# A change to a kernel

A Trainium2 kernel in Tile for eight cores. Each change is traced through the code before it is run; then its result is given, and at the end why.

## The inputs

From the reference program:

~~~python
D_MODEL = 1024
BATCH = 1
SEQ = 1024
DEPTH = 1
DA_HEADS = 4
DA_QK_DIM = 64
DA_V_DIM = 2 * DA_QK_DIM
DA_QK_WIDTH = DA_HEADS * 2 * DA_QK_DIM
DA_WIDTH = DA_HEADS * DA_V_DIM
DN_HEADS = 4
DN_K_DIM = 128
DN_V_DIM = 128
DN_WIDTH = DN_HEADS * DN_V_DIM
DN_QKV_WIDTH = DN_HEADS * (2 * DN_K_DIM + DN_V_DIM)
CONV_WIDTH = 4
CHUNK = 64
MIX_WIDTH = DA_WIDTH + DN_WIDTH
D_FF = 4 * D_MODEL
Q_BLOCK = 128
EPS = 1e-6
IN_WIDTH = 2 * DA_QK_WIDTH + DA_WIDTH + DN_QKV_WIDTH + DN_WIDTH + 2 * DN_HEADS
SPLIT_1 = DA_QK_WIDTH
SPLIT_2 = SPLIT_1 + DA_QK_WIDTH
SPLIT_3 = SPLIT_2 + DA_WIDTH
SPLIT_4 = SPLIT_3 + DN_QKV_WIDTH
SPLIT_5 = SPLIT_4 + DN_WIDTH
SPLIT_6 = SPLIT_5 + DN_HEADS
kernel_name = "hymba_diffattn_gdn_sqrelu"
_drawn_inputs = setup_float32
def setup_float32(seed: int = 0) -> dict:
    key = jax.random.key(0)
    ks = jax.random.split(key, 20)
    f32 = jnp.float32
    nrm = lambda k, shape, s: jax.random.normal(k, shape, f32) * s
    dt = jnp.exp(jax.random.uniform(ks[12], (DEPTH, DN_HEADS), f32, math.log(1e-3), math.log(1e-1)))
    return {
        "x": jax.random.normal(ks[0], (BATCH, SEQ, D_MODEL), f32),
        "norm1_w": 1.0 + nrm(ks[1], (DEPTH, D_MODEL), 0.02),
        "w_in": nrm(ks[2], (DEPTH, D_MODEL, IN_WIDTH), D_MODEL ** -0.5),
        "lambda_q1": nrm(ks[3], (DEPTH, DA_QK_DIM), 0.1),
        "lambda_k1": nrm(ks[4], (DEPTH, DA_QK_DIM), 0.1),
        "lambda_q2": nrm(ks[5], (DEPTH, DA_QK_DIM), 0.1),
        "lambda_k2": nrm(ks[6], (DEPTH, DA_QK_DIM), 0.1),
        "q_norm_w": 1.0 + nrm(ks[7], (DEPTH, DA_QK_DIM), 0.02),
        "k_norm_w": 1.0 + nrm(ks[8], (DEPTH, DA_QK_DIM), 0.02),
        "da_out_norm_w": 1.0 + nrm(ks[9], (DEPTH, DA_V_DIM), 0.02),
        "conv_w": nrm(ks[10], (DEPTH, CONV_WIDTH, DN_QKV_WIDTH), CONV_WIDTH ** -0.5),
        "A_log": jnp.log(jax.random.uniform(ks[11], (DEPTH, DN_HEADS), f32, 1.0, 16.0)),
        "dt_bias": dt + jnp.log(-jnp.expm1(-dt)),
        "dn_out_norm_w": 1.0 + nrm(ks[13], (DEPTH, DN_V_DIM), 0.02),
        "w_out": nrm(ks[14], (DEPTH, MIX_WIDTH, D_MODEL), MIX_WIDTH ** -0.5),
        "norm2_w": 1.0 + nrm(ks[15], (DEPTH, D_MODEL), 0.02),
        "w_up": nrm(ks[16], (DEPTH, D_MODEL, D_FF), D_MODEL ** -0.5),
        "w_down": nrm(ks[17], (DEPTH, D_FF, D_MODEL), D_FF ** -0.5),
    }
def setup_float32(seed=0):
    import zlib
    import numpy as np
    out = dict(_drawn_inputs(seed))
    spreads = {}
    factors = {'lambda_q1': 4.156,
     'lambda_k1': 3.019,
     'lambda_q2': 8.0,
     'q_norm_w': 5.334,
     'k_norm_w': 5.876,
     'da_out_norm_w': 5.063,
     'dn_out_norm_w': 7.342,
     'norm2_w': 3.504}
    for name, (base, spread) in spreads.items():
        noise = np.random.default_rng([zlib.crc32(name.encode()), seed]).standard_normal(out[name].shape)
        drawn = base * np.exp(spread * noise) if base else spread * noise
        out[name] = __import__('jax').numpy.asarray(drawn.astype(out[name].dtype))
    for name, factor in factors.items():
        out[name] = (out[name] * factor).astype(out[name].dtype)
    return out
def setup_inputs():
    return {k: jnp.asarray(v).astype(jnp.bfloat16) for k, v in setup_float32(0).items()}
~~~

## The kernel

This version passes the check below. Parts that the changes do not touch are left out, as marked.

~~~python
import numpy as np
import ml_dtypes
from concourse import mybir
import concourse.bass as bass
BF = mybir.dt.bfloat16
F32 = mybir.dt.float32
F16 = mybir.dt.float16
A = mybir.AluOpType
AF = mybir.ActivationFunctionType
X = mybir.AxisListType.X
EPS = 1e-6
NEG = -1e30
# ... lines 13 to 15 left out
def _consts():
    p = np.arange(128)[:, None]
    f = np.arange(128)[None, :]
    h = {"ident": (p == f)}
    h["m1"] = -((f == p + 1) & (p % 2 == 0)).astype(np.float32)
# ... lines 21 to 23 left out
    b = {"ident": (p == f)}
    b["mnq"] = np.where(f >= p, 0.0, NEG)
    b["causal"] = np.where(f <= p, 0.0, NEG)
# ... lines 27 to 30 left out
    cf = np.concatenate([(p <= f), np.ones((128, 128))], 1).astype(np.float32)
    return list(h), cat(h).astype(np.float16), list(b), cat(b).astype(ml_dtypes.bfloat16), cf
def kernel(tc, ins, outs):
    nc = tc.nc
    V, S, G, T = nc.vector, nc.scalar, nc.gpsimd, nc.tensor
    pid = nc.partition_id()
    off = pid * 128 + (pid // 4) * 1024
    hd = pid % 4
    x = ins["x"][0]
    win = ins["w_in"][0]
    out = outs[0][0]
    groups = [list(range(8))]
    hn, ch_np, bn, cb_np, cf_np = _consts()
    with tc.sbuf_pool(name="main", bufs=1) as sb:
# ... lines 45 to 47 left out
        pre_cm = tc.sbuf_pool(name="pre", bufs=1)
        mid = mid_cm.__enter__()
        pre = pre_cm.__enter__()
        xo = mid.tile([128, 1024], BF, name="xo")
        nc.sync.dma_start(out=xo[:], in_=x[bass.ds(pid * 128, 128), :])
        chh = mid.tile([128, ch_np.shape[1]], F16, name="chh")
        cht = nc.inline_tensor(ch_np, name="cht")
        cb = mid.tile([128, cb_np.shape[1]], BF, name="cb")
        cbt = nc.inline_tensor(cb_np, name="cbt")
        cf = mid.tile([128, 256], F32, name="cf")
        pa = sb.tile([20, 128], BF, name="pa")
        pb = sb.tile([12, 128], BF, name="pb")
        wab = sb.tile([128, 8, 8], BF, name="wab")
        adt = sb.tile([128, 2, 4], BF, name="adt")
        lamv = pre.tile([128, 4, 64], BF, name="lamv")
        w = pre.tile([128, 8, 3, 128], BF, name="w")
        S.dma_start(out=pa[0:8, :], in_=ins["norm1_w"][0].rearrange("(k p) -> k p", p=128))
        S.dma_start(out=wab[:], in_=win[:, 3584:3592].rearrange("(k p) c -> p k c", p=128))
        S.dma_start(out=adt[:, 0, :], in_=ins["A_log"][0:1, :].to_broadcast([128, 4]))
        S.dma_start(out=adt[:, 1, :], in_=ins["dt_bias"][0:1, :].to_broadcast([128, 4]))
        nc.sync.dma_start(out=cb[:, 0:128], in_=cbt[:, 0:128])
# ... lines 69 to 79 stand in the diff
        for c in range(2):
            nc.sync.dma_start(out=pb[10:11, c * 64:(c + 1) * 64], in_=ins["q_norm_w"][0:1, :])
            nc.sync.dma_start(out=pb[11:12, c * 64:(c + 1) * 64], in_=ins["k_norm_w"][0:1, :])
        for i, n in enumerate(("lambda_q1", "lambda_k1", "lambda_q2", "lambda_k2")):
            nc.sync.dma_start(out=lamv[:, i, :], in_=ins[n][0:1, :].to_broadcast([128, 64]))
        H = {n: chh[:, i * 128:(i + 1) * 128] for i, n in enumerate(hn)}
        C = {n: cb[:, i * 128:(i + 1) * 128] for i, n in enumerate(bn)}
        ident, identB = H["ident"], C["ident"]
        triF, onesF = cf[:, 0:128], cf[:, 128:256]
        levels = (2, 4, 8, 16, 32, 64)
        D2 = pre.tile([128, 1024], F16, name="D2")
        E2 = pre.tile([128, 1024], F16, name="E2")
        br = pre.tile([128, 1024], F16, name="br")
        sca = pre.tile([128, 4, 8], F32, name="sca")
        gp = pre.tile([128, 2, 8], BF, name="gp")
        ng = pre.tile([128, 3, 8], F32, name="ng")
# ... lines 96 to 101 stand in the diff
        gown = sb.tile([128, 8], F32, name="gown")
        gall = pre.tile([128, 8, 8], F32, name="gall")
        snd = sb.tile([128, 8, 128], BF, name="snd")
        rcv = sb.tile([128, 8, 128], BF, name="rcv")
        par = sb.tile([128, 20], F32, name="par")
        prb = sb.tile([128, 12], F32, name="prb")
        n1, n2, onw, qkw = par[:, 0:8], prb[:, 0:8], prb[:, 8:10], prb[:, 10:12]
        epsc = sb.tile([128, 2], F32, name="epsc")
        V.memset(epsc[:, 0:1], EPS)
        V.memset(epsc[:, 1:2], 1.0)
        P = pre.tile([128, 3, 1027], F16, name="P")
# ... lines 113 to 116 left out
        S.preload_act_table_set("natural_log_exp_and_others")
        with tc.sbuf_pool(name="fr", bufs=1) as wk, tc.psum_pool(name="frp", bufs=1) as ps:
            w16 = wk.tile([128, 8, 384], F16, name="w16")
            wrm = wk.tile([128, 512], BF, name="wrm")
            V.memset(wrm[:], 0.0)
            wps = ps.tile([128, 512], F32, name="wps", tag="pp", bufs=6)
# ... lines 123 to 128 left out
            S.activation(jk[:], xo[:], AF.Square, accum_out=ss[:])
            S.activation(ss[:], ss[:], AF.Ln, bias=epsc[:, 0:1], scale=1.0 / 1024)
            S.activation(ss[:], ss[:], AF.Exp, scale=-0.5)
            pap = ps.tile([128, 20], F32, name="pap", tag="tiny", bufs=1)
# ... lines 133 to 135 left out
            V.tensor_tensor(wab2[:], wab[:], n1.unsqueeze(2).to_broadcast([128, 8, 8]), A.mult)
            xs_ = wk.tile([128, 1024], F16, name="xs_")
            V.tensor_scalar(xs_[:], xo[:], ss[:], None, A.mult)
            tp = ps.tile([128, 8, 128], F16, name="tp", tag="xtp", bufs=1)
            for k in range(8):
                T.transpose(tp[:, k, :], xs_[:, k * 128:(k + 1) * 128], ident)
            for q in range(4):
                if q % 2 == 0:
                    V.tensor_copy(mine[:, 2 * q:2 * q + 2, :], tp[:, 2 * q:2 * q + 2, :])
                else:
                    S.copy(mine[:, 2 * q:2 * q + 2, :], tp[:, 2 * q:2 * q + 2, :])
            ab = ps.tile([128, 8], F32, name="ab", tag="tiny", bufs=1)
# ... lines 148 to 155 stand in the diff
            sp = wk.tile([128, 8], F32, name="sp")
            V.scalar_tensor_tensor(sp[:], xs[:], -1.0, xs[:], A.mult, A.min)
            S.activation(sp[:], sp[:], AF.Exp)
            S.activation(sp[:], sp[:], AF.Ln, bias=epsc[:, 1:2])
            eA = wk.tile([128, 4], F32, name="eA")
# ... lines 161 to 168 stand in the diff
                    incs.append(cc.remote_dma_broadcast_einops(
# ... lines 170 to 176 stand in the diff
                cc.wait_inc(cc.sems[2], incs[2], acquire=[xq[2][:]])
                cc.wait_inc(cc.sems[3], incs[3], acquire=[xq[3][:]])
            G.tensor_copy(wz[0:1, 0, 0:2], xq[3][0:1, 0, 0, 0:2])
            nc.sync.dma_start(out=wz[:], in_=win[:, 3072:3584].rearrange("(k p) c -> p k c", p=128))
            for e in range(2):
                nc.sync.dma_start(out=wo[:, 4 * e:4 * e + 4, :], in_=ins["w_out"][0][512 * e:512 * e + 512, :].rearrange("(k p) c -> p k c", p=128))
            for e in range(NWU):
                nc.sync.dma_start(out=wu[:, :, 512 * e:512 * e + 512], in_=ins["w_up"][0][:, 512 * e:512 * e + 512].rearrange("(k p) c -> p k c", p=128))
# ... lines 185 to 192 stand in the diff
                pp[c] = ps.tile([128, 512], F32, name="pp", tag="pp", bufs=6)
            def pmm(q, js):
                for (j, hf) in js:
# ... lines 196 to 203 stand in the diff
            V.tensor_copy(sp1[:], gall[:, :, bass.ds(hd + 4, 1)])
            V.tensor_copy(gp[:, 0, :], g[:])
            V.tensor_tensor(gp[:, 1, :], g[:], gp[:, 0, :], A.subtract)
            V.tensor_tensor(g[:], gp[:, 0, :], gp[:, 1, :], A.add)
            S.activation(sca[:, 0, :], sp1[:], AF.Exp, scale=-1.0)
            V.tensor_copy(b16[:], sca[:, 0, :])
            cum = ps.tile([128, 2, 8], F32, name="cum", tag="tiny", bufs=1)
            T.matmul(cum[:, 0, :], triF, g[:], start=True, stop=True)
            T.matmul(cum[:, 1, :], onesF, g[:], start=True, stop=True)
            gc = wk.tile([128, 2, 8], F32, name="gc")
            V.tensor_copy(gc[:], cum[:])
            V.tensor_scalar(ng[:, 0, :], gc[:, 0, :], -1.0, None, A.mult)
# ... lines 216 to 221 stand in the diff
            T.matmul(pbp[:], pb[:], identB[0:12, 0:12], start=True, stop=True)
            V.tensor_copy(prb[:], pbp[:])
            for n, c in enumerate(jh):
                pmm(3, [c])
                j, hf = c
                dst = P[:, j, 3 + hf * 512:3 + (hf + 1) * 512]
                if n % 2 == 0:
                    S.copy(dst, pp[c][:])
                else:
                    V.tensor_copy(dst, pp[c][:])
        ms_cm.__exit__(None, None, None)
        ms_cm = tc.manual_schedule(engines={mybir.EngineType.Activation})
        ms_cm.__enter__()
# ... lines 235 to 241 stand in the diff
                qkf = wk.tile([128, 2], F32, name="qkf")
                qT = wk.tile([128, 1024], F16, name="qT")
                kT = wk.tile([128, 1024], F16, name="kT")
                vt = wk.tile([128, 8, 128], F16, name="vt")
                def qknorm(j, hf, dst):
                    hs = slice(hf * 512, (hf + 1) * 512)
                    Pj = P[:, j, 3 + hf * 512:515 + hf * 512]
                    sq = wk.tile([128, 512], BF, name="sq", tag="sq", bufs=2)
                    V.tensor_tensor(sq[:], Pj, Pj, A.mult)
                    sm = bank("sm")
                    T.matmul(sm[:], C["bones"], sq[:], start=True, stop=True)
                    rf = wk.tile([128, 512], F32, name="rf", tag="rf", bufs=2)
                    S.activation(rf[:], sm[:], AF.Ln, bias=epsc[:, 0:1], scale=1.0 / 64)
                    S.activation(rf[:], rf[:], AF.Exp, scale=-0.5)
                    def fin_():
# ... lines 257 to 263 stand in the diff
                    V.tensor_copy(vt[:, 4 * hf:4 * hf + 4, :], pv[:])
                V.tensor_scalar(qkf[:, 0:1], qkw[:, 0:1], 0.125, None, A.mult)
                V.tensor_copy(qkf[:, 1:2], qkw[:, 1:2])
                f1 = qknorm(1, 0, kT)
                f2 = qknorm(1, 1, kT)
                f1()
                f3 = qknorm(0, 1, qT)
                f2()
                vtrans(0)
                f3()
                vtrans(1)
                for i in range(2):
                    V.tensor_tensor(lt[:, i, :], lamv[:, 2 * i, :], lamv[:, 2 * i + 1, :], A.mult)
                V.tensor_reduce(ls[:], lt[:], X, A.add)
                S.activation(ls[:], ls[:], AF.Exp)
                V.memset(sgn[:, 0:1], 1.0)
                V.tensor_tensor(sgn[:, 1:2], ls[:, 1:2], ls[:, 0:1], A.subtract)
                V.tensor_scalar(sgn[:, 1:2], sgn[:, 1:2], -0.2, None, A.add)
                def scores(i):
                    sl = slice(i * 128, (i + 1) * 128)
                    n = (i + 1) * 128
# ... lines 285 to 301 stand in the diff
                    V.reciprocal(li[:], li[:])
# ... lines 303 to 309 stand in the diff
                        ap_ = bank("ap_")
# ... lines 311 to 320 stand in the diff
                    for j in range(i + 1):
                        T.matmul(o, aT[:, j * 128:(j + 1) * 128], vt[:, j, :], start=(j == 0), stop=(j == i))
                    os_ = wk.tile([128, 128], F32, name="os_", tag="os", bufs=2)
                    om = wk.tile([128, 1], F32, name="om", tag="om", bufs=2)
                    S.activation(os_[:], o, AF.Square, accum_out=om[:])
                    S.activation(om[:], om[:], AF.Ln, bias=epsc[:, 0:1], scale=1.0 / 128)
                    S.activation(om[:], om[:], AF.Exp, scale=-0.5)
                    V.tensor_scalar(snd[:, i, :], o, om[:], None, A.mult)
                order = [7, 6, 5, 4, 3, 2, 1, 0]
                sv = {}
                av = {}
                for t in range(10):
                    if t < 8:
                        sv[t] = scores(order[t])
                    if t == 0:
                        qknorm(0, 0, qT)()
# ... lines 337 to 340 left out
        with cond.Else():
            with tc.sbuf_pool(name="dn", bufs=1) as wk, tc.psum_pool(name="dnp", bufs=1) as ps:
                def bank(name, dt=F32, w_=512):
                    return ps.tile([128, w_], dt, name=name, tag="bk", bufs=7)
                def bc4(ap):
                    return ap.unsqueeze(1).to_broadcast([128, 4, 128])
                def v4(ap):
                    return ap.rearrange("p (a b) -> p a b", a=4)
                def pick(ap, s, hi):
                    return ap.rearrange("p (a t s) -> p a t s", t=2, s=s)[:, :, hi, :]
                S.preload_act_table_set("exp_and_others")
                mhalf = wk.tile([128, 1], F32, name="mhalf")
                V.memset(mhalf[:], -0.5)
                hat = wk.tile([128, 3, 1024], F16, name="hat")
                qh, kh, vh = hat[:, 0, :], hat[:, 1, :], hat[:, 2, :]
                qn = wk.tile([128, 1024], F16, name="qn")
                kn = wk.tile([128, 1024], F16, name="kn")
                kb = wk.tile([128, 1024], F16, name="kb")
                uw = wk.tile([128, 8, 256], F16, name="uw")
                QKT = wk.tile([128, 8, 128], F16, name="QKT")
# ... lines 361 to 366 stand in the diff
                        T.matmul(cp[:], cwd[:, 4 * j + t, :], P[:, j, hf * 512 + t:hf * 512 + t + 512], start=(t == 0), stop=(t == 3))
                    th = wk.tile([128, 512], F32, name="th", tag="th", bufs=2)
                    S.activation(th[:], cp[:], AF.Tanh)
                    V.scalar_tensor_tensor(hat[:, j, hf * 512:(hf + 1) * 512], th[:], 1.0, cp[:], A.add, A.mult)
                def decay(b):
                    R2 = bank("R2")
                    for i in range(4):
                        for q in range(2):
# ... lines 375 to 396 stand in the diff
                    rs = wk.tile([128, 4], F32, name="rs", tag="rs", bufs=2)
                    V.tensor_scalar(rs[:], s2[:], EPS, 1.0 if j == 1 else 128.0, A.add, A.mult)
                    rr = wk.tile([128, 4], F16, name="rr", tag="rr", bufs=4)
                    G.tensor_tensor(rr[:], rs[:], mhalf[:].to_broadcast([128, 4]), A.pow)
                    return rr
                def nrm2(b, j, rr):
                    bs = slice(b * 512, (b + 1) * 512)
                    nb = bank("nb")
                    for i in range(4):
                        T.matmul(nb[:, i * 128:(i + 1) * 128], rr[:, i:i + 1].to_broadcast([128, 128]), ident, start=True, stop=True)
                    V.tensor_tensor((kn if j == 1 else qn)[:, bs], hat[:, j, bs], nb[:], A.mult)
                    if j == 1:
                        V.tensor_tensor(kb[:, bs], kn[:, bs], br[:, bs], A.mult)
                st_ = {}
                ls_ = [slice(i * 128, (i + 1) * 128) for i in range(4)]
                css = [[slice((4 * b + i) * 128, (4 * b + i + 1) * 128) for i in range(4)] for b in range(2)]
                def build_k(b):
                    bs = slice(b * 512, (b + 1) * 512)
                    KK = bank("KK")
                    for i in range(4):
# ... lines 417 to 434 stand in the diff
                def build_q(b):
                    qg = st_[b][4]
                    bs = slice(b * 512, (b + 1) * 512)
                    QK = bank("QK")
                    for i in range(4):
# ... lines 440 to 462 stand in the diff
                    Xp = bank("Xp", w_=256)
                    for i in range(4):
                        T.matmul(Xp[:, i * 64:(i + 1) * 64], Ls[s][:, ls_[i]], pick(tm[:, ls_[i]], s, 0), start=True, stop=True)
                    S.copy(pick(xf, s, 0), Xp[:].rearrange("p (a s) -> p a s", s=s))
                def lev_t(b, s):
                    Ls, tt, tm, rhs, qg = st_[b]
                    xf = Xf[s][:, b, :]
                    if s < 64:
                        Tm = bank("Tm", w_=256)
                        for i in range(4):
                            T.matmul(Tm[:, i * 64:(i + 1) * 64], tt[:, ls_[i]], pick(xf[:, ls_[i]], s, 0), start=True, stop=True)
                    Tn = bank("Tn", w_=256)
                    for i in range(4):
                        T.matmul(Tn[:, i * 64:(i + 1) * 64], xf[:, ls_[i]], pick(tt[:, ls_[i]], s, 1), start=True, stop=True)
                    if s < 64:
                        lo = pick(tm[:], s, 0)
                        V.tensor_tensor(lo, Tm[:].rearrange("p (a s) -> p a s", s=s), lo, A.add)
                    up = pick(tt[:], s, 1)
                    V.tensor_tensor(up, Tn[:].rearrange("p (a s) -> p a s", s=s), up, A.add)
                def solve(b):
                    Ls, tt, tm, rhs, qg = st_[b]
                    ch = [4 * b + i for i in range(4)]
                    ls_ = [slice(i * 128, (i + 1) * 128) for i in range(4)]
                    for hp in range(2):
                        up = bank("up")
                        for q in range(2):
                            i = 2 * hp + q
                            T.matmul(up[:, q * 256:(q + 1) * 256], tt[:, ls_[i]], rhs[:, i, :], start=True, stop=True)
                        dst = uw[:, 4 * b + 2 * hp:4 * b + 2 * hp + 2, :].rearrange("p a b -> p (a b)")
                        if hp == 0:
                            S.copy(dst, up[:])
                        else:
# ... lines 495 to 507 stand in the diff
                    sp_[n] = bank("sp_", w_=128)
                    T.matmul(sp_[n][:], kdec[:, n, :], uw[:, n, 0:128], start=True, stop=(n == 0), skip_group_check=True)
                def scan_s(n):
                    st = state[0]
                    if n > 0:
                        T.matmul(sp_[n][:], AT[:, n, :], st[:], start=False, stop=True, skip_group_check=True)
                    new = wk.tile([128, 128], F16, name="st", tag="st", bufs=9)
                    V.tensor_copy(new[:], sp_[n][:])
                    state[0] = new
                    return st
                def outp(n, st):
                    op = bank("op", w_=128)
                    T.matmul(op[:], QKT[:, n, :], uw[:, n, 0:128], start=True, stop=(n == 0))
                    if n > 0:
                        T.matmul(op[:], Qe[:, n, :], st[:], start=False, stop=True)
                    os_ = wk.tile([128, 128], F32, name="os_", tag="os", bufs=2)
                    om = wk.tile([128, 1], F32, name="om", tag="om", bufs=4)
                    S.activation(os_[:], op[:], AF.Square, accum_out=om[:])
                    S.activation(om[:], om[:], AF.Ln, bias=epsc[:, 0:1], scale=1.0 / 128)
                    S.activation(om[:], om[:], AF.Exp, scale=-0.5)
                    def fin_():
                        V.tensor_scalar(snd[:, n, :], op[:], om[:], None, A.mult)
                    return fin_
# ... lines 531 to 585 stand in the diff
                scan_u(1)
                st0 = scan_s(0)
                st1 = scan_s(1)
                o0 = outp(0, st0)
                scan_u(2)
                st2 = scan_s(2)
                solve(1)
                o0()
                o1 = outp(1, st1)
# ... lines 595 to 623 left out
        G.tensor_copy(wu2[0:1, 0, 0:2], rcv[0:1, 0, 0:2])
# ... lines 625 to 630 left out
        with tc.sbuf_pool(name="tl", bufs=1) as wk, tc.psum_pool(name="tlp", bufs=1) as ps:
            zp = ps.tile([128, 512], F32, name="zp", tag="bk", bufs=4)
            for k in range(8):
                T.matmul(zp[:], xob[:, k, :], wz[:, k, :], start=(k == 0), stop=(k == 7))
            wp = ps.tile([128, 512], F32, name="wp", tag="bk", bufs=4)
# ... lines 636 to 640 left out
            V.tensor_tensor(mx[:], rcv[:, 4:8, :], sz[:], A.mult)
            onf = wk.tile([128, 2], F32, name="onf")
            V.tensor_scalar(onf[:, 0:1], onw[:, 0:1], 0.8, None, A.mult)
            V.tensor_copy(onf[:, 1:2], onw[:, 1:2])
            mT = wk.tile([128, 8, 128], BF, name="mT")
            for hf in range(2):
                mp = ps.tile([128, 4, 128], BF, name="mp", tag="tp", bufs=2)
                for i in range(4):
                    T.transpose(mp[:, i, :], (rcv[:, i, :] if hf == 0 else mx[:, i, :]), C["ident"])
                V.tensor_scalar(mT[:, 4 * hf:4 * hf + 4, :], mp[:], onf[:, hf:hf + 1], None, A.mult)
# ... lines 651 to 655 left out
            for hf in range(2):
                hs = slice(hf * 512, (hf + 1) * 512)
                yp = ps.tile([128, 512], F32, name="yp", tag="bk", bufs=4)
                for k in range(8):
                    T.matmul(yp[:], mT[:, k, :], wo[:, k, hs], start=(k == 0), stop=(k == 7))
                V.tensor_tensor(x1[:, hs], yp[:], xo[:, hs], A.add)
                S.copy(x1b[:, hs], x1[:, hs])
                S.activation(u[:, 0:4, :].rearrange("p a b -> p (a b)"), x1[:, hs], AF.Square, accum_out=ssx[:, hf:hf + 1])
                hp = ps.tile([128, 4, 128], BF, name="hp", tag="tp", bufs=2)
                for i in range(4):
                    T.transpose(hp[:, i, :], x1b[:, hf * 512 + i * 128:hf * 512 + (i + 1) * 128], C["ident"])
                V.tensor_tensor(h2[:, 4 * hf:4 * hf + 4, :], hp[:], n2[:, 4 * hf:4 * hf + 4].unsqueeze(2).to_broadcast([128, 4, 128]), A.mult)
            r2s = wk.tile([128, 1], F32, name="r2s")
            V.tensor_tensor(r2s[:], ssx[:, 0:1], ssx[:, 1:2], A.add)
            V.tensor_scalar(r2s[:], r2s[:], 1.0 / 1024, EPS, A.mult, A.add)
            V.reciprocal(r2s[:], r2s[:])
            for m in range(8):
                upp = ps.tile([128, 4, 128], F32, name="upp", tag="bk", bufs=4)
# ... lines 674 to 679 left out
                V.tensor_tensor(u[:, 4 * m:4 * m + 4, :], rl[:], rl[:], A.mult)
            fin = wk.tile([128, 4, 256], BF, name="fin")
            allo = wk.tile([128, 4, 8, 256], BF, name="allo")
            for c in range(4):
                dp = ps.tile([128, 256], F32, name="dp", tag="dp", bufs=2)
                for k in range(32):
                    T.matmul(dp[:], u[:, k, :], wd[:, k, 256 * c:256 * c + 256], start=(k == 0), stop=(k == 31))
                V.scalar_tensor_tensor(fin[:, c, :], dp[:], r2s[:], x1[:, 256 * c:256 * c + 256], A.mult, A.add)
# ... lines 688 to 695 left out
~~~

## The check

Each version is built for the chip and then run in the instruction-level simulator with its race detector on. The run must end, and the outputs must be finite and agree with the reference within bounds. A version can fail by a data race, a semaphore race, a deadlock, NaN or inf, wrong values, a read of memory that it has not written, or a refusal by the build. The simulator fills memory that was never written with NaN and refuses most reads of bytes that still belong to an earlier tile. Tile gives a tile its slot at its first write; tiles of one tag take their slots in the order in which the code first writes them, while other ready work may be reordered; a deadlock over slots is found when the kernel is built.

## Change 1, to the kernel above

~~~diff
--- before.py
+++ after.py
@@ -69,11 +69,8 @@
         nc.sync.dma_start(out=chh[:, 0:128], in_=cht[:, 0:128])
         for j in range(3):
             nc.sync.dma_start(out=pa[8 + 4 * j:12 + 4 * j, :], in_=ins["conv_w"][0][:, bass.ds(hd * 128 + j * 512, 128)])
-        for j in (1, 0, 2):
+        for j in (1, 0):
             nc.sync.dma_start(out=w[:, :, j, :], in_=win[:, bass.ds(off + j * 512, 128)].rearrange("(k p) c -> p k c", p=128))
-        nc.sync.dma_start(out=cf[:], in_=nc.inline_tensor(cf_np, name="cft")[:, :])
-        nc.sync.dma_start(out=cb[:, 128:], in_=cbt[:, 128:])
-        nc.sync.dma_start(out=chh[:, 128:], in_=cht[:, 128:])
         nc.sync.dma_start(out=pb[0:8, :], in_=ins["norm2_w"][0].rearrange("(k p) -> k p", p=128))
         nc.sync.dma_start(out=pb[8:9, :], in_=ins["da_out_norm_w"][0:1, :])
         nc.sync.dma_start(out=pb[9:10, :], in_=ins["dn_out_norm_w"][0:1, :])
@@ -96,6 +93,7 @@
         b16 = pre.tile([128, 8], F16, name="b16")
         cwd = pre.tile([128, 12, 128], F16, name="cwd")
         Xf = {s: pre.tile([128, 2, 512], F16, name="Xf%d" % s) for s in levels}
+        Ls_ = {s: pre.tile([128, 2, 512], F16, name="Ls%d" % s) for s in levels}
         xob = mid.tile([128, 8, 128], BF, name="xob")
         mine = mid.tile([128, 8, 128], F16, name="mine")
         xq = [pre.tile([128, 8, 2, 128], F16, name="xq%d" % q) for q in range(4)]
@@ -148,8 +146,9 @@
             for k in range(8):
                 T.matmul(ab[:], mine[:, k, :], wab2[:, k, :], start=(k == 0), stop=(k == 7))
             warm(8)
-            V.tensor_scalar(w16[:, 0, :], w[:, 0].rearrange("p a b -> p (a b)"), n1[:, 0:1], None, A.mult)
-            V.tensor_scalar(w16[:, 1, :], w[:, 1].rearrange("p a b -> p (a b)"), n1[:, 1:2], None, A.mult)
+            wf = w[:].rearrange("p k a b -> p k (a b)")
+            def fold(k, c0, c1):
+                V.tensor_scalar(w16[:, k, c0:c1], wf[:, k, c0:c1], n1[:, k:k + 1], None, A.mult)
             xs = wk.tile([128, 8], F32, name="xs")
             V.tensor_tensor(xs[:, 0:4], ab[:, 0:4], adt[:, 1, :], A.add)
             V.tensor_scalar(xs[:, 4:8], ab[:, 4:8], -1.0, None, A.mult)
@@ -161,8 +160,13 @@
             S.activation(eA[:], adt[:, 0, :], AF.Exp)
             V.scalar_tensor_tensor(gown[:], xs[:], 0.0, sp[:], A.max, A.add)
             V.scalar_tensor_tensor(gown[:, 0:4], gown[:, 0:4], -1.0, eA[:], A.mult, A.mult)
-            for k in range(2, 8):
-                V.tensor_scalar(w16[:, k, :], w[:, k].rearrange("p a b -> p (a b)"), n1[:, k:k + 1], None, A.mult)
+            for k in range(8):
+                fold(k, 0, 256)
+            for k in range(8):
+                fold(k, 256, 384)
+            for s in levels:
+                V.memset(Xf[s][:], 0.0)
+                V.memset(Ls_[s][:], 0.0)
             with tc.collective(replica_groups=groups, shared_outs=[t[:] for t in xq] + [gall[:]], sems=5) as cc:
                 incs = []
                 for q in range(4):
@@ -170,7 +174,11 @@
                         xq[q][:].rearrange("p r k f -> p r (k f)"), mine[:, 2 * q:2 * q + 2, :].rearrange("p k f -> p (k f)"),
                         remote_sem=cc.sems[q], repeat="R p f -> S p R f"))
                     if q == 1:
+                        G.dma_start(out=w[:, :, 2, :], in_=win[:, bass.ds(off + 1024, 128)].rearrange("(k p) c -> p k c", p=128))
                         incg = cc.remote_dma_broadcast_einops(gall[:], gown[:], remote_sem=cc.sems[4], repeat="R p f -> S p R f")
+                G.dma_start(out=cf[:], in_=nc.inline_tensor(cf_np, name="cft")[:, :])
+                G.dma_start(out=cb[:, 128:], in_=cbt[:, 128:])
+                G.dma_start(out=chh[:, 128:], in_=cht[:, 128:])
                 cc.wait_inc(cc.sems[0], incs[0], acquire=[xq[0][:]])
                 cc.wait_inc(cc.sems[1], incs[1], acquire=[xq[1][:]])
                 cc.wait_inc(cc.sems[4], incg, acquire=[gall[:]])
@@ -185,8 +193,6 @@
             for t in range(12):
                 G.tensor_scalar(cwd[:, t, :], ident, par[:, 8 + t:9 + t], 0.5, A.mult, A.mult)
             G.tensor_tensor(xob[:], mine[:], n1.unsqueeze(2).to_broadcast([128, 8, 128]), A.mult)
-            for s in levels:
-                G.memset(Xf[s][:], 0.0)
             jh = [(1, 0), (1, 1), (0, 0), (0, 1), (2, 0), (2, 1)]
             pp = {jh[0]: wps}
             for c in jh[1:]:
@@ -196,8 +202,10 @@
                     for k in range(2):
                         T.matmul(pp[j, hf][:], w16[:, 2 * q + k, j * 128:(j + 1) * 128], xq[q][:, 4 * hf:4 * hf + 4, k, :],
                                  start=(q == 0 and k == 0), stop=(q == 3 and k == 1))
-            pmm(0, jh)
-            pmm(1, jh)
+            pmm(0, jh[:4])
+            pmm(1, jh[:4])
+            pmm(0, jh[4:])
+            pmm(1, jh[4:])
             g = wk.tile([128, 8], F32, name="g")
             sp1 = wk.tile([128, 8], F32, name="sp1")
             V.tensor_copy(g[:], gall[:, :, bass.ds(hd, 1)])
@@ -216,6 +224,7 @@
             V.tensor_tensor(ng[:, 1, :], gc[:, 0, :], sp1[:], A.subtract)
             V.tensor_tensor(ng[:, 2, :], gc[:, 1, :], gc[:, 0, :], A.subtract)
             S.activation(sca[:, 1:3, :], ng[:, 1:3, :], AF.Exp)
+            V.tensor_scalar(sca[:, 1, :], sca[:, 1, :], -1.0, None, A.mult)
             S.activation(sca[:, 3, :], gc[:, 1, :], AF.Exp)
             pmm(2, jh)
             pbp = ps.tile([128, 12], F32, name="pbp", tag="tiny", bufs=1)
@@ -235,7 +244,7 @@
         with tc.If(pid < 4) as cond:
             with tc.sbuf_pool(name="at", bufs=1) as wk, tc.psum_pool(name="atp", bufs=1) as ps:
                 def bank(name, dt=F32, w_=512):
-                    return ps.tile([128, w_], dt, name=name, tag="bk", bufs=4)
+                    return ps.tile([128, w_], dt, name=name, tag="bk", bufs=2)
                 lt = wk.tile([128, 2, 64], F32, name="lt")
                 ls = wk.tile([128, 2], F32, name="ls")
                 sgn = wk.tile([128, 2], F32, name="sgn")
@@ -257,7 +266,7 @@
                         V.scalar_tensor_tensor(dst[:, hs], Pj, qkf[:, j:j + 1], rf[:], A.mult, A.mult)
                     return fin_
                 def vtrans(hf):
-                    pv = ps.tile([128, 4, 128], F16, name="pv", tag="bk", bufs=4)
+                    pv = ps.tile([128, 4, 128], F16, name="pv", tag="bk", bufs=2)
                     for q in range(4):
                         i = 4 * hf + q
                         T.transpose(pv[:, q, :], P[:, 2, 3 + i * 128:131 + i * 128], ident)
@@ -285,17 +294,16 @@
                     nm = wk.tile([128, 2], F32, name="nm", tag="nm", bufs=3)
                     li = wk.tile([128, 2], F32, name="li", tag="li", bufs=3)
                     pr = wk.tile([128, 2, 1024], F16, name="pr", tag="pr", bufs=3)
+                    sc = [ps.tile([128, 1024], F32, name="sc", tag="sc", bufs=3) for c in range(2)]
+                    for b in range(0, n, 512):
+                        e = min(n, b + 512)
+                        for c in range(2):
+                            cs = slice(c * 64, (c + 1) * 64)
+                            T.matmul(sc[c][:, b:e], qT[cs, sl], kT[cs, b:e], start=True, stop=e < n)
                     for c in range(2):
-                        cs = slice(c * 64, (c + 1) * 64)
-                        sc = ps.tile([128, 1024], F32, name="sc", tag="sc", bufs=2)
-                        for b in range(0, n, 512):
-                            e = min(n, b + 512)
-                            last = e == n
-                            T.matmul(sc[:, b:e], qT[cs, sl], kT[cs, b:e], start=True, stop=not last)
-                            if last:
-                                T.matmul(sc[:, n - 128:n], C["ident"], C["causal"], start=False, stop=True)
-                        V.tensor_reduce(nm[:, c:c + 1], sc[:, 0:n], X, A.max, negate=True)
-                        S.activation(pr[:, c, 0:n], sc[:, 0:n], AF.Exp, bias=nm[:, c:c + 1], accum_out=li[:, c:c + 1])
+                        T.matmul(sc[c][:, n - 128:n], C["ident"], C["causal"], start=False, stop=True)
+                        V.tensor_reduce(nm[:, c:c + 1], sc[c][:, 0:n], X, A.max, negate=True)
+                        S.activation(pr[:, c, 0:n], sc[c][:, 0:n], AF.Exp, bias=nm[:, c:c + 1], accum_out=li[:, c:c + 1])
                     return li, pr
                 def combine(i, li, pr):
                     n = (i + 1) * 128
@@ -303,7 +311,7 @@
                     V.tensor_tensor(li[:], li[:], sgn[:], A.mult)
                     dg = wk.tile([128, 2, 128], F16, name="dg", tag="dg", bufs=2)
                     for c in range(2):
-                        V.tensor_scalar(dg[:, c, :], ident, li[:, c:c + 1], None, A.mult)
+                        G.tensor_scalar(dg[:, c, :], ident, li[:, c:c + 1], None, A.mult)
                     aT = wk.tile([128, 1024], F16, name="aT", tag="aT", bufs=3)
                     for b in range(0, n, 512):
                         e = min(n, b + 512)
@@ -311,10 +319,7 @@
                         for j in range(b, e, 128):
                             for c in range(2):
                                 T.matmul(ap_[:, j - b:j - b + 128], pr[:, c, j:j + 128], dg[:, c, :], start=(c == 0), stop=(c == 1))
-                        if b == 0:
-                            V.tensor_copy(aT[:, b:e], ap_[:, 0:e - b])
-                        else:
-                            S.copy(aT[:, b:e], ap_[:, 0:e - b])
+                        S.copy(aT[:, b:e], ap_[:, 0:e - b])
                     return aT
                 def outp(i, aT):
                     o = bank("o")[:, 0:128]
@@ -361,6 +366,7 @@
                 AT = wk.tile([128, 8, 128], F16, name="AT")
                 Qe = wk.tile([128, 8, 128], F16, name="Qe")
                 kdec = wk.tile([128, 8, 128], F16, name="kdec")
+                dgl = wk.tile([128, 8, 128], F16, name="dgl")
                 def conv(hf, j):
                     cp = bank("cp")
                     for t in range(4):
@@ -375,22 +381,23 @@
                             T.matmul(R2[:, i * 128:(i + 1) * 128], gp[:, q, 4 * b + i:4 * b + i + 1].to_broadcast([128, 128]), C["tri"],
                                      start=(i == 0 and q == 0), stop=True, skip_group_check=True)
                     S.activation(E2[:, b * 512:(b + 1) * 512], R2[:], AF.Exp)
+                    for i in range(4):
+                        T.matmul(R2[:, i * 128:(i + 1) * 128], C["ident"], C["mnq"], start=False, stop=True, skip_group_check=True)
+                    for i in range(4):
+                        n = 4 * b + i
+                        S.activation(D2[:, n * 128:(n + 1) * 128], R2[:, i * 128:(i + 1) * 128], AF.Exp, bias=ng[:, 0, n:n + 1])
+                def betas(b):
                     B = bank("B")
                     for i in range(4):
                         T.matmul(B[:, i * 128:(i + 1) * 128], b16[:, 4 * b + i:4 * b + i + 1].to_broadcast([128, 128]), ident, start=True, stop=True)
-                    V.tensor_copy(br[:, b * 512:(b + 1) * 512], B[:])
-                    def fin_mm():
-                        for i in range(4):
-                            T.matmul(R2[:, i * 128:(i + 1) * 128], C["ident"], C["mnq"], start=False, stop=True, skip_group_check=True)
-                    def fin_act():
-                        for i in range(4):
-                            n = 4 * b + i
-                            S.activation(D2[:, n * 128:(n + 1) * 128], R2[:, i * 128:(i + 1) * 128], AF.Exp, bias=ng[:, 0, n:n + 1])
-                    return fin_mm, fin_act
+                    S.copy(br[:, b * 512:(b + 1) * 512], B[:])
                 def nrm1(b, j):
                     bs = slice(b * 512, (b + 1) * 512)
                     sq = wk.tile([128, 512], BF, name="sq", tag="sq", bufs=2)
-                    V.tensor_tensor(sq[:], hat[:, j, bs], hat[:, j, bs], A.mult)
+                    if j == 1:
+                        V.tensor_tensor(sq[:], hat[:, j, bs], hat[:, j, bs], A.mult)
+                    else:
+                        S.activation(sq[:], hat[:, j, bs], AF.Square)
                     s2 = ps.tile([128, 4], F32, name="s2", tag="tiny", bufs=1)
                     for i in range(4):
                         T.matmul(s2[:, i:i + 1], sq[:, i * 128:(i + 1) * 128], C["ones"][:, 0:1], start=True, stop=True)
@@ -417,18 +424,22 @@
                         T.matmul(KK[:, ls_[i]], kn[:, css[b][i]], kb[:, css[b][i]], start=True, stop=True)
                     LT = wk.tile([128, 512], F16, name="LT", tag="LT", bufs=2)
                     V.tensor_tensor(LT[:], KK[:], D2[:, bs], A.mult)
+                    L1 = wk.tile([128, 512], F16, name="L1", tag="L1", bufs=2)
+                    tt = wk.tile([128, 512], F16, name="tt", tag="tt", bufs=2)
+                    V.tensor_tensor(v4(L1[:]), v4(LT[:]), bc4(H["m1"]), A.mult)
+                    V.tensor_tensor(v4(tt[:]), v4(L1[:]), bc4(ident), A.add)
+                    t0 = bank("t0")
+                    for i in range(4):
+                        T.matmul(t0[:, ls_[i]], tt[:, ls_[i]], ident, start=True, stop=True)
+                    tm = wk.tile([128, 512], F16, name="tm", tag="tm", bufs=2)
+                    S.copy(tm[:], t0[:])
                     Ls = {}
-                    for s in (1,) + levels:
-                        Ls[s] = wk.tile([128, 512], F16, name="Ls%d" % s, tag="Ls%d" % s, bufs=2)
-                        (V if s <= 4 else G).tensor_tensor(v4(Ls[s][:]), v4(LT[:]), bc4(H["m%d" % s]), A.mult)
-                        if s == 1:
-                            tt = wk.tile([128, 512], F16, name="tt", tag="tt", bufs=2)
-                            V.tensor_tensor(v4(tt[:]), v4(Ls[1][:]), bc4(ident), A.add)
-                            t0 = bank("t0")
-                            for i in range(4):
-                                T.matmul(t0[:, ls_[i]], tt[:, ls_[i]], ident, start=True, stop=True)
-                            tm = wk.tile([128, 512], F16, name="tm", tag="tm", bufs=2)
-                            S.copy(tm[:], t0[:])
+                    for s in levels:
+                        Ls[s] = Ls_[s][:, b, :]
+                        m = H["m%d" % s]
+                        hv = lambda ap: ap.rearrange("p (a u t s) -> p a u t s", a=4, t=2, s=s)[:, :, :, 1, :]
+                        mv = pick(m, s, 1).unsqueeze(1).to_broadcast([128, 4, 64 // s, s])
+                        (V if s <= 4 else G).tensor_tensor(hv(Ls[s]), hv(LT[:]), mv, A.mult)
                     rhs = wk.tile([128, 4, 256], F16, name="rhs", tag="rhs", bufs=2)
                     qg = wk.tile([128, 512], F16, name="qg", tag="qg", bufs=2)
                     st_[b] = (Ls, tt, tm, rhs, qg)
@@ -440,23 +451,25 @@
                         T.matmul(QK[:, ls_[i]], kn[:, css[b][i]], qn[:, css[b][i]], start=True, stop=True)
                     V.tensor_tensor(QKT[:, 4 * b:4 * b + 4, :].rearrange("p a b -> p (a b)"), QK[:], D2[:, bs], A.mult)
                     G.tensor_tensor(qg[:], qn[:, bs], E2[:, bs], A.mult)
+                def sc4(q, b):
+                    return sca[:, q, 4 * b:4 * b + 4].unsqueeze(2).to_broadcast([128, 4, 128])
                 def build_tk(b):
                     rhs = st_[b][3]
-                    tk = bank("tk", F16)
-                    for i in range(4):
-                        T.transpose(tk[:, ls_[i]], kn[:, css[b][i]], ident)
-                    for i in range(4):
-                        n = 4 * b + i
-                        S.activation(rhs[:, i, 128:256], tk[:, ls_[i]], AF.Copy, scale=sca[:, 1, n:n + 1])
-                        V.tensor_scalar(kdec[:, n, :], tk[:, ls_[i]], sca[:, 2, n:n + 1], None, A.mult)
+                    tk = ps.tile([128, 4, 128], F16, name="tk", tag="bk", bufs=7)
+                    for i in range(4):
+                        T.transpose(tk[:, i, :], kn[:, css[b][i]], ident)
+                    tks = wk.tile([128, 4, 128], F16, name="tks", tag="tks", bufs=2)
+                    S.copy(tks[:], tk[:])
+                    G.tensor_tensor(rhs[:, :, 128:256], tks[:], sc4(1, b), A.mult)
+                    G.tensor_tensor(kdec[:, 4 * b:4 * b + 4, :], tks[:], sc4(2, b), A.mult)
                 def build_tv(b):
                     rhs = st_[b][3]
-                    tv = bank("tv", F16)
-                    for i in range(4):
-                        T.transpose(tv[:, ls_[i]], vh[:, css[b][i]], ident)
-                    for i in range(4):
-                        n = 4 * b + i
-                        S.activation(rhs[:, i, 0:128], tv[:, ls_[i]], AF.Copy, scale=sca[:, 0, n:n + 1])
+                    tv = ps.tile([128, 4, 128], F16, name="tv", tag="bk", bufs=7)
+                    for i in range(4):
+                        T.transpose(tv[:, i, :], vh[:, css[b][i]], ident)
+                    tvs = wk.tile([128, 4, 128], F16, name="tvs", tag="tks", bufs=2)
+                    S.copy(tvs[:], tv[:])
+                    G.tensor_tensor(rhs[:, :, 0:128], tvs[:], sc4(0, b), A.mult)
                 def lev_x(b, s):
                     Ls, tt, tm, rhs, qg = st_[b]
                     xf = Xf[s][:, b, :]
@@ -495,13 +508,14 @@
                             V.tensor_copy(dst, up[:])
                     Ap = bank("Ap")
                     for i, n in enumerate(ch):
-                        T.matmul(Ap[:, ls_[i]], uw[:, n, 128:256], kdec[:, n, :], start=True, stop=True)
-                    for i, n in enumerate(ch):
-                        V.scalar_tensor_tensor(AT[:, n, :], ident, sca[:, 3, n:n + 1], Ap[:, ls_[i]], A.mult, A.subtract)
+                        T.matmul(Ap[:, ls_[i]], uw[:, n, 128:256], kdec[:, n, :], start=True, stop=False)
+                        T.matmul(Ap[:, ls_[i]], ident, dgl[:, n, :], start=False, stop=True)
+                    S.copy(AT[:, 4 * b:4 * b + 4, :].rearrange("p a b -> p (a b)"), Ap[:])
                     Qp = bank("Qp")
                     for i, n in enumerate(ch):
-                        T.matmul(Qp[:, ls_[i]], uw[:, n, 128:256], QKT[:, n, :], start=True, stop=True)
-                    V.tensor_tensor(Qe[:, 4 * b:4 * b + 4, :].rearrange("p a b -> p (a b)"), qg[:], Qp[:], A.subtract)
+                        T.matmul(Qp[:, ls_[i]], uw[:, n, 128:256], QKT[:, n, :], start=True, stop=False)
+                        T.matmul(Qp[:, ls_[i]], ident, qg[:, ls_[i]], start=False, stop=True)
+                    V.tensor_copy(Qe[:, 4 * b:4 * b + 4, :].rearrange("p a b -> p (a b)"), Qp[:])
                 state = [None]
                 sp_ = {}
                 def scan_u(n):
@@ -531,55 +545,55 @@
                 conv(0, 1)
                 conv(1, 1)
                 rk0 = nrm1(0, 1)
-                d0mm, d0act = decay(0)
+                decay(0)
+                betas(0)
                 rk1 = nrm1(1, 1)
-                conv(0, 0)
+                conv(0, 2)
                 nrm2(0, 1, rk0)
-                d0mm()
-                d0act()
-                d1mm, d1act = decay(1)
+                betas(1)
+                build_k(0)
+                decay(1)
                 nrm2(1, 1, rk1)
-                build_k(0)
-                d1mm()
-                d1act()
-                conv(1, 0)
+                lev_x(0, 2)
                 build_k(1)
-                lev_x(0, 2)
-                rq0 = nrm1(0, 0)
                 lev_t(0, 2)
                 lev_x(1, 2)
-                rq1 = nrm1(1, 0)
+                conv(1, 2)
                 lev_x(0, 4)
                 lev_t(1, 2)
-                conv(0, 2)
+                conv(0, 0)
                 lev_t(0, 4)
                 lev_x(1, 4)
-                nrm2(0, 0, rq0)
+                conv(1, 0)
+                S.preload_act_table_set("natural_log_exp_and_others")
                 lev_x(0, 8)
                 lev_t(1, 4)
-                conv(1, 2)
-                S.preload_act_table_set("natural_log_exp_and_others")
+                build_tk(0)
+                rq0 = nrm1(0, 0)
                 lev_t(0, 8)
                 lev_x(1, 8)
-                nrm2(1, 0, rq1)
+                build_tv(0)
+                rq1 = nrm1(1, 0)
                 lev_x(0, 16)
                 lev_t(1, 8)
-                build_tk(0)
+                for n in range(8):
+                    V.tensor_scalar(dgl[:, n, :], ident, sca[:, 3, n:n + 1], None, A.mult)
+                nrm2(0, 0, rq0)
+                build_tk(1)
                 lev_t(0, 16)
                 lev_x(1, 16)
-                build_tv(0)
+                nrm2(1, 0, rq1)
+                build_q(0)
                 lev_x(0, 32)
                 lev_t(1, 16)
-                build_q(0)
+                build_tv(1)
                 lev_t(0, 32)
                 lev_x(1, 32)
-                build_tk(1)
+                build_q(1)
                 lev_x(0, 64)
                 lev_t(1, 32)
-                build_tv(1)
                 lev_t(0, 64)
                 lev_x(1, 64)
-                build_q(1)
                 solve(0)
                 lev_t(1, 64)
                 scan_u(0)
~~~

### Trace

1. The hunks, in order.
- Loads: `w[:, :, 2, :]`, `cf`, `cb[:, 128:]` and `chh[:, 128:]` leave the sync queue.
- `Ls_`: six new F16 tiles [128, 2, 512] in `pre`.
- Folding: `wf` and `fold(k, c0, c1)` replace the whole-row scaling into `w16`.
- After `gown`: eight folds of columns 0:256, eight of 256:384, then memsets of `Xf` and `Ls_` on V.
- Collective: four loads are issued from G, with `w` part 2 in the `q == 1` trip.
- `G.memset(Xf)` goes, `pmm` is reordered, and `sca[:, 1]` is negated.
- Attention: `bk` goes from 4 to 2, `sc` from 2 to 3, `dg` moves to G, and the `aT` copy moves to S.
- Delta branch: new `dgl`, `betas`, half-width `Ls` products, `tks`, diagonal and `qg` added by matmul, and a new call order.

2. The weight tile: who writes which bytes? `w` is [128, 8, 3, 128] BF. The remaining sync loop is `for j in (1, 0)`: trip 1 writes `w[:, :, 1, :]`, trip 2 writes `w[:, :, 0, :]`. Per partition and per k that is columns 0..255 of the flattened 384. Columns 256..383 get their only printed writer in `G.dma_start(out=w[:, :, 2, :], ...)`, inside the collective.

3. Who reads columns 256..383, and when? `wf = w[:].rearrange("p k a b -> p k (a b)")` puts a = 2 at 256:384.
- First loop: k = 0, 3, 7 read 0:256, which holds j = 0 and 1, both loaded.
- Second loop: `fold(k, 256, 384)`. k = 0 reads `wf[:, 0, 256:384]`, which is `w[:, 0, 2, :]`; k = 7 reads `w[:, 7, 2, :]`.

All eight calls stand before `with tc.collective(...)`, so before the trip `q == 1`. The helper is a plain Python function called there, not one deferred into the collective.

4. Could the dependency tracking place the load first? Dependencies are taken from the access history in traced order. When a fold is traced, nothing has written those bytes, so it acquires no wait on the later DMA. When the DMA is traced, it sees earlier readers and becomes a write after read: it must wait for the folds. The ordering edge therefore fixes the wrong order. The old line `for j in (1, 0, 2)` supplied the missing write and is gone. The left-out spans are outside the changed passage and show no other load of `w`; the printed lines give none. The tile has its slot from the j = 1 load, so the read lands in its own slot, on bytes never written.

5. What follows? The folds multiply unfilled bytes (NaN in the simulator) by `n1` into `w16[:, k, 256:384]`. `pmm` with j = 2 uses `w16[..., 256:384]`, so `P[:, 2, ...]`, the values of both branches, would be NaN. The unwritten read is the first event.

6. Other moved constants: is anything read before its new load? The earlier transposes use `ident`, which is `chh[:, 0:128]`, still on sync. `identB` is `cb[:, 0:128]`, also still on sync. `triF`, `onesF`, `C["bones"]`, `C["tri"]` and `H["m1"]` are read after the collective closes, and the G loads precede them in the trace. These close.

7. PSUM in the attention branch: `sc` is 1024 × 4 = 4096 bytes, two banks; three slots take 6, plus `bk` 2, total 8 of 8. Does `sc` stall? One `scores` call takes two slots; the next call's first tile takes the third, and its second waits for the earlier first tile's Exp, which needs nothing later. With n = 128, the trip b = 0 has e = n, so `stop` is False and the causal matmul closes it. With n = 640, b = 0 closes at 512 and b = 512 stays open for the mask. With n = 1024 the second bank's last 128 columns get the mask. `dg` on G reads only SBUF operands, so GpSimd's lack of PSUM access is not touched.

8. Delta branch signs: `sca[:, 1]` negative makes `rhs[:, :, 128:256]` and then `uw[..., 128:256]` negative, so `Ap` plus `dgl` equals the old diagonal minus product, and `Qp` plus `qg` likewise. For each i the pair with `start=True, stop=False` then `start=False` runs before i + 1 opens. The Trainium skill's PSUM page says a first matmul clears the bank's bits, not data, so finished slices keep their sums. `tk` and `tv` are evacuated by S before G reads `tks`.

9. `Ls_`: the memsets cover all bytes before the half writes. For s = 2, `hv` has shape [128, 4, 32, 2] and `mv` is [128, 32, 2] broadcast over 4; for s = 64 it is [128, 4, 1, 64]. Shapes agree. The mask definitions for these levels are left out.

10. Space: `Ls_` adds 6 × 2048 = 12288 bytes to `pre`; the delta pool drops six double-buffered 1024-byte tags, also 12288, and adds `dgl` 2048 and `tks` 2048. The total cannot be formed because several pools are left out, so a refusal for space remains only a possibility.

11. Weighing: the read of `w[:, k, 2, :]` ahead of its only load is fixed on every schedule, since the tracked edge makes the load wait for the reader. NaN in the values is its consequence. No other printed place shows a fault. The forecast is a failure by a read of memory never written, with NaN as the likeliest alternative label.

Verdict before the run: it reads memory that it has not written, or goes out of bounds (chance of passing: 3 in 100).

### Result

The version read memory that it had not written, or went out of bounds.

~~~text
concourse.bass_interp.WorkerFailure: Worker process crashed during simulation: 1 (exit code 1), 2 (exit code 1), 3 (exit code 1), 4 (exit code 1), 5 (exit code 1), 7 (exit code 1), 8 (exit code 1)
Worker 1 raised RuntimeError: Attempt to read data for sbuf tensor w_122 (id: 15) accessed memory that's uninitialized
(The other workers' errors are in this exception's `raised`, and on stderr.)
~~~

## Trying a fix

Steps 3 and 4 found this fault: the message's `w_122`, read uninitialized on worker 1, is `w`, whose columns 256:384 `fold(k, 256, 384)` reads before their load. The repair must trace those eight folds after `G.dma_start` and before `pmm(0, jh[4:])`, keeping the late load.

~~~diff
--- before.py
+++ after.py
@@ -163,6 +163,4 @@
             for k in range(8):
                 fold(k, 0, 256)
-            for k in range(8):
-                fold(k, 256, 384)
             for s in levels:
                 V.memset(Xf[s][:], 0.0)
@@ -205,4 +203,6 @@
             pmm(0, jh[:4])
             pmm(1, jh[:4])
+            for k in range(8):
+                fold(k, 256, 384)
             pmm(0, jh[4:])
             pmm(1, jh[4:])
~~~

Each moved fold now follows the load of `w[:, :, 2, :]`, so it waits for that load, and both j = 2 `pmm` calls follow the folds. The first four groups read only `w16` columns 0:256. No tile or PSUM bank is added. A second fault could still have been hidden, in the collective's G loads, the reordered delta branch or the rounding of `dgl` to F16; the printed shapes and orders speak against it. Chance of passing: 85 in 100.

The patched version passed the check.

The patched version passed: the run confirms that the eight folds of columns 256:384 now follow their load; it was not run on a chip. The patch cures the fault and keeps the late load and the split `pmm` order. It gives up folding that part ahead of the collective. Directly after the collective block would likely do as well. The two hunks belong together, and neither was tested alone.

## Why change 1 failed

The deciding rule comes from Tile's tracking of access history in the order of the code: a read waits only for writes traced before it. Before the change, the sync loop `for j in (1, 0, 2)` stood ahead of every scaling of `w` into `w16`, so each read of part 2 had its load to wait for.

A chip would be harmed too (not run): the folds would scale whatever bytes SBUF held there, and `pmm` with j = 2 would carry them into `P[:, 2, ...]`.

The trace in hindsight. Steps 2 to 4 decided it, and they hold. Step 5's NaN in `P` was not reached, since the read itself stopped the run. Step 4 leaned partly on left-out spans, but the message confirms that some byte read had not been written.

Step 9 left the mask definitions open and step 10 the space total; the build completed, so space is settled for this version. The patched version keeps the attention, sign and `Ls_` changes of steps 7 to 9, and passed with them.

To carry over. When a change moves one part's load of a tile to a later place in the code, check each read of that part against the load's new place: under Tile a read traced before the load gets no wait on it, and the load waits for the read instead.
